# A change to a kernel

A Trainium2 kernel in raw Bass. Each change is traced through the code before it is run; then its result is given, and at the end why.

## The inputs

From the reference program:

~~~python
D_MODEL = 1024
BATCH = 1
SEQ = 256
DEPTH = 2
CTX_LEN = 256
GRID_W = 64
N_HEADS = 8
HEAD_DIM = 64
ATT_W = N_HEADS * HEAD_DIM
WIN_ROWS = 8
WIN_COLS = 16
HY_W = 512
HY_ORDER = 2
HY_SHORT = 3
HY_EMB = 33
HY_BANDS = (HY_EMB - 1) // 2
HY_FILT = 64
HY_DECAY_TARGET = 1e-2
HY_FAST_PCT = 0.3
HY_SLOW_PCT = 1.5
HY_MAX_DECAY = math.log(HY_DECAY_TARGET) / HY_FAST_PCT
HY_MIN_DECAY = math.log(HY_DECAY_TARGET) / HY_SLOW_PCT
HY_DECAY_SHIFT = 0.05
PROJ_W = 3 * ATT_W + 3 * HY_W + 2 * D_MODEL
D_FF = 2816
N_EXPERTS = 8
TOP_K = 2
N_DENSE = (DEPTH + 1) // 2
N_MOE = DEPTH // 2
N_MOD = 6
EPS = 1e-6
kernel_name = "hybrid_na_hyena_moe_dit_block"
_drawn_inputs = setup_inputs
def setup_inputs(seed: int = 0) -> dict:
    key = jax.random.key(seed)
    ks = jax.random.split(key, 32)
    f32 = jnp.float32
    def nrm(k, shape, s):
        return s * jax.random.normal(k, shape, f32)
    D = D_MODEL
    return {
        'x': nrm(ks[0], (BATCH, SEQ, D), 1.0),
        'c': nrm(ks[1], (BATCH, D), 1.0),
        'ctx': nrm(ks[2], (BATCH, CTX_LEN, D), 1.0),
        'c_ctx': nrm(ks[3], (D,), 1.0),
        'w_mod': nrm(ks[4], (DEPTH, D, N_MOD * D), 0.5 * D ** -0.5),
        'b_mod': nrm(ks[5], (DEPTH, N_MOD * D), 0.02),
        'norm1_g': 1.0 + nrm(ks[6], (DEPTH, D), 0.02),
        'norm2_g': 1.0 + nrm(ks[7], (DEPTH, D), 0.02),
        'w_in': nrm(ks[8], (DEPTH, D, PROJ_W), D ** -0.5),
        'rpb': nrm(ks[9], (DEPTH, N_HEADS, 2 * WIN_ROWS - 1, 2 * WIN_COLS - 1), 0.1),
        'hy_conv_w': nrm(ks[10], (DEPTH, HY_SHORT, 3 * HY_W), HY_SHORT ** -0.5),
        'hy_conv_b': nrm(ks[11], (DEPTH, 3 * HY_W), 0.02),
        'hy_w1': nrm(ks[12], (DEPTH, HY_EMB, HY_FILT), HY_EMB ** -0.5),
        'hy_b1': nrm(ks[13], (DEPTH, HY_FILT), 0.1),
        'hy_w2': nrm(ks[14], (DEPTH, HY_FILT, HY_FILT), HY_FILT ** -0.5),
        'hy_b2': nrm(ks[15], (DEPTH, HY_FILT), 0.1),
        'hy_w3': nrm(ks[16], (DEPTH, HY_FILT, HY_ORDER * HY_W), 0.05 * HY_FILT ** -0.5),
        'hy_freq': 1.0 + nrm(ks[17], (DEPTH, 2, HY_FILT), 0.02),
        'hy_bias': nrm(ks[18], (DEPTH, HY_ORDER, HY_W), 0.5),
        'w_pa': nrm(ks[19], (DEPTH, ATT_W, D), ATT_W ** -0.5),
        'w_pb': nrm(ks[20], (DEPTH, HY_W, D), HY_W ** -0.5),
        'w_o': nrm(ks[21], (DEPTH, D, D), D ** -0.5),
        'ffn_w1': nrm(ks[22], (N_DENSE, D, D_FF), D ** -0.5),
        'ffn_w3': nrm(ks[23], (N_DENSE, D, D_FF), D ** -0.5),
        'ffn_w2': nrm(ks[24], (N_DENSE, D_FF, D), D_FF ** -0.5),
        'moe_router': nrm(ks[25], (N_MOE, D, N_EXPERTS), D ** -0.5),
        'moe_w1': nrm(ks[26], (N_MOE, N_EXPERTS, D, D_FF), D ** -0.5),
        'moe_w3': nrm(ks[27], (N_MOE, N_EXPERTS, D, D_FF), D ** -0.5),
        'moe_w2': nrm(ks[28], (N_MOE, N_EXPERTS, D_FF, D), D_FF ** -0.5),
        'final_g': 1.0 + nrm(ks[29], (D,), 0.02),
    }
def setup_inputs(seed=0):
    import zlib
    import numpy as np
    out = dict(_drawn_inputs(seed))
    spreads = {}
    factors = {'norm1_g': 6.966,
     'norm2_g': 15.917,
     'rpb': 48.185,
     'hy_conv_b': 8.0,
     'hy_b1': 3.435,
     'hy_b2': 2.899,
     'hy_freq': 8.0,
     'final_g': 8.87}
    for name, (base, spread) in spreads.items():
        noise = np.random.default_rng([zlib.crc32(name.encode()), seed]).standard_normal(out[name].shape)
        drawn = base * np.exp(spread * noise) if base else spread * noise
        out[name] = __import__('jax').numpy.asarray(drawn.astype(out[name].dtype))
    for name, factor in factors.items():
        out[name] = (out[name] * factor).astype(out[name].dtype)
    return out
~~~

## The kernel

This version passes the check below. Parts that the changes do not touch are left out, as marked.

~~~python
import math
from contextlib import ExitStack
import numpy as np
import concourse.bass as bass
from concourse import mybir
F32 = mybir.dt.float32
R32 = mybir.dt.float32r
U32 = mybir.dt.uint32
ALU = mybir.AluOpType
ACT = mybir.ActivationFunctionType
AX = mybir.AxisListType.X
P = 128
D = 1024
DK = D // P
L = 256
TOK = 2 * L
PROJ = 5120
ATT_W, HY_W = 512, 512
# ... lines 19 to 28 left out
BINS = 128
HALF = 64
# ... lines 31 to 50 left out
SHIFT1, SCALE1, GATE1, SHIFT2, SCALE2, GATE2 = range(6)
CAP, GRP = 96, 32
ROUNDS = 3
FF_W = (256, 256, 192)
# ... lines 55 to 58 left out
GATHERS = ((0, 1), (2, 3, 4), (5, 6, 7))
# ... lines 60 to 63 left out
for e_ in range(8):
    SEQ += [(e_, "up1", 0), (e_, "up3", 0)] + [(e_ - 1, "down", 2)] * (e_ > 0)
    SEQ += [(e_, "up1", 1), (e_, "up3", 1), (e_, "down", 0), (e_, "up1", 2), (e_, "up3", 2), (e_, "down", 1)]
SEQ.append((7, "down", 2))
def units_of(kind, r):
    return 3 if kind == "down" and r == 2 else 4
FIRST = {s_: sum(units_of(*q_[1:]) for q_ in SEQ[:i_]) for i_, s_ in enumerate(SEQ)}
N_EXPERT_UNITS = sum(units_of(*q_[1:]) for q_ in SEQ)
def unit_bases():
    base, n = [{}, {}], 0
    for l in range(2):
        stages = [("u", U_U), ("qkv", QKV_U), ("merge", MERGE_U), ("wo", WO_U)]
        if l == 0:
            stages += [("up", UP_U), ("down", DOWN_U)]
# ... lines 78 to 81 left out
def build(nc, t, out):
    base, n_units = unit_bases()
    top = ExitStack()
    with top:
# ... lines 86 to 91 left out
        def part_of(name, spec=None, **sizes):
            a = SMALL_AT[name]
            ap = small[:, a:a + dict(SMALL)[name]]
            return ap.rearrange(spec, **sizes) if spec else ap
# ... lines 96 to 116 left out
        PS = top.enter_context(nc.psum_tensor("psum", [P, 8, 512], F32))
# ... lines 118 to 124 left out
        HH = sb(st, "h_hi", [P, DK, TOK], R32)
        HL = sb(st, "h_lo", [P, DK, TOK], R32)
        def place(name, kb, shape, dt=F32):
            with ExitStack() as here:
                if kb:
                    sb(here, "gap_" + name, [P, int(kb * 256)])
                return sb(here, name, shape, dt)
        spec = place("filter_spectra", 0, [BINS, 2, 5, HY_W])
        dftf = place("dft_forward", 20, [P, 2, 4 * BINS])
        dfti = place("dft_inverse", 24, [BINS, 3, L])
# ... lines 135 to 137 left out
        arg = place("sine_argument", 37, [P, 2, L])
        turns = place("sine_turns", 39, [P, L])
        spart = place("sine_part", 40, [P, L])
        act0 = place("filter_act0", 41, [P, L])
        mrow0 = place("first_rows", 42, [P, BLK])
# ... lines 143 to 149 stand in the diff
        fw3s = [fw3[:], mring[:, 0, 0:2 * HY_W].rearrange("p (o c) -> p o c", o=2)]
        mslots = [place("mod0_units_a", 84, [P, 2048]), place("mod0_units_b", 92, [P, 2048]),
                  place("mod0_units_c", 51, [P, 2048])]
        mslot1, mslot2 = place("mod0_units_d", 27, [P, 2048]), place("mod0_units_e", 59, [P, 2048])
        mslots_late = [place(f"mod0_units_late{n}", kb, [P, 2048]) for n, kb in enumerate((0, 8, 16, 28))]
        VT = place("tokens_major", 51, [P, 2, HY_W])
        Y = place("product_spectrum", 59, [BINS, 3, HY_W])
        pt = place("product_terms", 75, [BINS, 2, HY_W])
# ... lines 158 to 164 left out
        S = place("scores", 75, [P, 2, TOK])
# ... lines 166 to 224 left out
        evac = sem("evac")
# ... lines 226 to 234 left out
        f_pe, f_po, f_ac, f_dv = (sem("f_" + s) for s in ("pe", "po", "ac", "dv"))
# ... lines 236 to 259 left out
        z_d, z_yh, z_yl, z_c = (sem("z_" + s) for s in ("down", "yh", "yl", "copy"))
# ... lines 261 to 273 left out
        evb, n = [{}, {}], 0
        for l in range(2):
            n += 2 * (l == 0)
            for name, count in (("u", U_U), ("qkv", QKV_U), ("merge", 0), ("wo", WO_U)) + \
                    ((("up", 0), ("down", DK)) if l == 0 else ()):
                evb[l][name] = n
# ... lines 280 to 286 stand in the diff
        items_before = [0, 16, 32, 48, 56]
        def unit_at(g, e, kind, r):
            return N_EXPERT_UNITS * g + FIRST[e, kind, r]
        def done_at(g, e, kind, r):
            return unit_at(g, e, kind, r) + units_of(kind, r)
        def y_before(g, e):
# ... lines 293 to 307 left out
        def up_out(bank, w):
            return PS[:, bank:bank + 2, :].rearrange("p b (r f) -> p (b r) f", f=BLK)[:, 0:ROUNDS, 0:w]
        def part_out(bank, r, w):
            return PS[:, bank + r // 2, r % 2 * BLK:r % 2 * BLK + w]
        block = top.enter_context(nc.Block())
        @block.sync
        def _(sp):
# ... lines 315 to 326 left out
            for l in range(2):
                b = base[l]
                if l == 0:
# ... lines 330 to 334 left out
                    sp.dma_start(dftks[0][:], t["dftk"]).then_inc(tap_in[0], 16)
# ... lines 336 to 358 left out
                for first, gate, proj in ((0, OFF_GB, 4), (8, OFF_GA, 0)):
                    for i in range(4):
                        free(b["merge"] + first + 2 * i)
                        load(0, 0, raw[:, 0, :], unit(t["w_in"][l], gate // BLK + i))
                        free(b["merge"] + first + 2 * i + 1)
# ... lines 364 to 372 left out
                if l == 0:
# ... lines 374 to 377 left out
                    def down_loads(i):
                        for s in range(2):
                            free(b["down"] + 2 * i + s)
# ... lines 381 to 416 left out
        def _(pool):
# ... lines 418 to 436 left out
            for l in range(2):
                if l == 1:
                    load(decays[1][:], t["decay"], tap_in[1])
                    load(dftks[1][:], t["dftk"], tap_in[1])
                    pool.wait_ge(unit_done, base[0]["down"])
# ... lines 442 to 462 left out
        def _(act):
            A = nc.scalar.activation
            def hi(u, s, half, n=2048):
# ... lines 466 to 468 left out
                A(WH[:, s, 0:n], raw[:, s, 0:n], ACT.Copy).then_inc(hi_done, 1)
            def gate_hi(u, i, j):
# ... lines 471 to 476 left out
                A(to, of, ACT.Copy).then_inc(hi_done if j else half_hi, 1)
# ... lines 478 to 480 left out
            def norm_square(q, k):
                c0 = norm_c0[q]
                if q >= 4:
                    if k >= 4:
                        act.wait_ge(n_pe, 8 * q + k - 3)
                    A(last_square(k), X[:, k, L:TOK], ACT.Square).then_inc(n_sq, 1)
# ... lines 487 to 489 left out
                elif 8 * q + k >= 2:
                    act.wait_ge(n_pe, 8 * q + k - 1)
                slot = k % 2
                A(sq[:, slot, c0:TOK], X[:, k, c0:TOK], ACT.Square).then_inc(n_sq, 1)
            def root_table():
                A(unused[:], eps[:, 0:1], ACT.Sqrt)
            def norm_root(q):
                c0 = norm_c0[q]
                act.wait_ge(n_pe, 8 * q + 8)
                A(rs[:, c0:TOK], PS[:, 0 if q >= 4 else 7, c0:TOK], ACT.Sqrt, bias=eps[:, 0:1], scale=1.0 / D).then_inc(n_rt, 1)
            def norm_hi(q, shift, hh, first=0, count=2 * DK):
                mb = MCH * (q // 2) + shift * DK
                streams = range(1 if q == 3 else 0, 2)
                todo = [(k, s) for k in range(DK) for s in streams]
                for j in range(first, min(first + count, len(todo))):
                    k, s = todo[j]
                    it = items_before[q] + j
                    act.wait_ge(n_t, it + 1)
                    dst = hh[:, k, 0:L] if q == 3 else hh[:, k, s * L:(s + 1) * L]
# ... lines 509 to 516 stand in the diff
            def filter_sine(j):
                act.wait_ge(f_po, j + 1)
                A((act0, act1)[j][:], arg[:, j, :], ACT.Sin).then_inc(f_ac, 1)
            conv_items = 0
            att_n = att_q = 0
            for l in range(2):
                b = base[l]
                c0 = 0 if l == 0 else L
                if l == 0:
# ... lines 526 to 535 left out
                    act.wait_ge(setup_done, 3)
                    A(svec[:, :, 0:2], cvec, ACT.Silu).then_inc(s_ready, 1)
                    act.wait_ge(x_in[1], 16)
                    for k in range(4, 6):
                        norm_square(0, k)
                    filter_sine(1)
# ... lines 542 to 565 stand in the diff
                    act.wait_ge(unit_done, b["u"] + n + 1)
                    for j in range(2):
                        m = 2 * n + j
                        A((UV, *UX)[m // 4][:, m % 4, c0:TOK], PS[:, 2 * (n % 2) + j, c0:TOK], ACT.Identity,
                          bias=cb[:, l, m:m + 1], scale=cw[:, l, 1, m:m + 1]).then_inc(c_ac, 1)
                def qkv_hi(n):
# ... lines 572 to 576 left out
                for o in range(2):
                    for s in range(l, 2):
# ... lines 579 to 582 left out
                        for c in range(2):
                            last = A(VT[:, c, :], PS[:, 4 + c, :], ACT.Copy)
# ... lines 585 to 587 left out
                        if o == 1:
                            act.wait_ge(y_z, n + 1)
                            A(OHH[:, :, s * L:(s + 1) * L], zt[:, :, :], ACT.Copy).then_inc(y_hi, 1)
# ... lines 591 to 596 left out
                A(V[:, 2:4, :], PS[:, 2:4, :], ACT.Copy).then_inc(evac, 1)
# ... lines 598 to 601 left out
                def probs_out(m):
# ... lines 603 to 606 left out
                    A(PTS[n // 2 % 2][:, n % 2, 0:width], PS[:, 6, 0:width], ACT.Copy).then_inc(a_pt, 1)
                def heads_out(qc):
                    act.wait_ge(a_on, att_q + 1)
                    A(OAH[:, :, qc * P:(qc + 1) * P], ON[:].rearrange("p (c q) -> p c q", c=4),
                      ACT.Copy).then_inc(a_hi, 1)
                for m in range(len(steps) + 4):
# ... lines 613 to 616 left out
                    if r == sig_at and i < 4:
                        act.wait_ge(unit_done, b["merge"] + 2 * i + 1)
                        act.wait_ge(g_part, 4 * l + i)
                        A(sq[:, :, c0:TOK], PS[:, 0:2, c0:TOK], ACT.Tanh, scale=0.5).then_inc(g_sig, 1)
                    if m < len(steps):
                        n, width = att_n + m, TOK if steps[m][0] >= 2 else L
                        act.wait_ge(a_sc, n + 1)
                        A(S[:, n % 2, 0:width], S[:, n % 2, 0:width], ACT.Exp, bias=nmax[:, n % 32:n % 32 + 1],
# ... lines 625 to 634 left out
                for i in range(4):
# ... lines 636 to 644 left out
                    sg, bank = sgs[i % 2], 4 * (i % 2)
                    A(sg[:, :, c0:TOK], PS[:, bank:bank + 2, c0:TOK], ACT.Tanh, scale=0.5).then_inc(m_sig, 1)
                    merge_hi(8 + 2 * i + 3)
                    act.wait_ge(m_sum, 4 * l + i + 1)
                    A(MH[:, 2 * i:2 * i + 2, c0:TOK], sg[:, :, c0:TOK], ACT.Identity, scale=0.5).then_inc(m_hi, 1)
                act.wait_ge(n_lo, items_before[2 * l + 1])
                root_table()
                for n in range(WO_U):
                    if l == 0 or n < 2:
                        hi(b["wo"] + n + 2, n % 2, b["wo"] // 2 + (n + 2) // 2)
                    act.wait_ge(evac, evb[l]["wo"] + n + 1)
                    for k in range(2 * n, 2 * n + 2):
                        norm_square(2 * l + 1, k)
                norm_root(2 * l + 1)
                if l == 0:
                    norm_hi(1, SHIFT2, HH)
                    act.nop().then_inc(up_silu, 1)
                    with act.Fori(0, NB) as i:
# ... lines 663 to 665 left out
                        A(sq[:, :, :], PS[:, 0:2, :], ACT.Silu).then_inc(up_silu, 1)
                        ahead_loop(b["up"], i, 2, 1)
                        act.wait_ge(up_mid, i + 2)
                        A(MDH[:, bass.ds(2 * i, 2), :], sq[:, :, :], ACT.Copy).then_inc(up_hi, 1)
                    act.wait_ge(up_lo, NB + 1)
                    root_table()
                    for m in range(DK):
# ... lines 673 to 675 left out
                        act.wait_ge(evac, evb[0]["down"] + m + 1)
# ... lines 677 to 680 left out
            def tokens_hi(hf):
                for c in range(2):
                    act.wait_ge(h_tr, 2 * hf + c + 1)
                    A(HTH[:, c, hf * 512:(hf + 1) * 512], PS[:, HTB[2 * hf + c], :], ACT.Copy).then_inc(h_ev, 1)
# ... lines 685 to 687 left out
            A(gt[:, :, 1:2], gt[:, :, 0:1], ACT.Exp).then_inc(r_ev, 1)
            def experts(g):
                def gathered(i):
                    for j in range(0, GATHER_STEPS[i], 2):
                        act.wait_ge(g_pe, gather_steps_before(g, i) + j + 1)
                        A(*gather_out(i, j), ACT.Copy).then_inc(g_act, 1)
                def silu(e, r):
# ... lines 695 to 698 left out
                    A(sil[:, :, 0:FF_W[r]], up_out(0, FF_W[r]), ACT.Silu).then_inc(e_silu, 1)
                def turned(e, r):
                    n = ROUNDS * (NE * g + e) + r
                    act.wait_ge(e_tr, 2 * n + 1)
                    if r:
                        act.wait_ge(e_use, done_at(g, e, "down", r - 1))
                    elif e:
                        act.wait_ge(e_use, done_at(g, e - 1, "down", 2))
                    of = PS[:, 6, 0:ROUNDS * P].rearrange("p (r j) -> p r j", r=ROUNDS)
                    A(midT[:, 0:3, :], of[:, :, 0:CAP], ACT.Copy)
                    A(midT[:, 3, :].rearrange("p (r j) -> p r j", r=ROUNDS), of[:, :, CAP:P], ACT.Copy).then_inc(e_t0, 1)
                def product_out(e):
                    act.wait_ge(e_use, done_at(g, e, "down", 2))
# ... lines 712 to 715 left out
                    A(YO[0:CAP, 0:3 * BLK].rearrange("p (r f) -> p r f", r=3), up_out(4, BLK)[0:CAP], ACT.Copy).then_inc(e_y0, 1)
                def weighted(e):
# ... lines 718 to 722 left out
                    A(YH[0:CAP, :], YO[0:CAP, :], ACT.Identity, scale=wslot[0:CAP, e:e + 1]).then_inc(e_yh, 1)
                def last_weighted():
# ... lines 725 to 728 left out
                    A(YH[0:CAP, 0:2 * BLK], PS[0:CAP, 4, :], ACT.Identity, scale=w).then_inc(z_yh, 1)
                    act.wait_ge(e_use, done_at(g, e, "down", 2))
                    A(YH[0:CAP, 2 * BLK:3 * BLK], PS[0:CAP, 5, 0:BLK], ACT.Identity, scale=w).then_inc(z_yh, 1)
                    act.wait_ge(z_c, g + 1)
                    A(YH[0:CAP, 3 * BLK:D], YO[0:CAP, 3 * BLK:D], ACT.Identity, scale=w).then_inc(z_yh, 1)
                def scatter_turned():
                    for q in range(4):
                        act.wait_ge(p_tr, 4 * g + q + 1)
                        A(selT[0:CAP, 2 * q:2 * q + 2, :], PS[0:CAP, 6 + q % 2, :].rearrange("p (e t) -> p e t", e=2), ACT.Copy).then_inc(p_selT, 1)
                    act.wait_ge(p_wpe, g + 1)
                    A(wslot[0:CAP, :], PS[0:CAP, 7, 0:NE], ACT.Copy).then_inc(p_w, 1)
# ... lines 740 to 757 left out
            def last_norm(q, g):
# ... lines 759 to 761 left out
                norm_root(q)
# ... lines 763 to 770 left out
        def _(dve):
# ... lines 772 to 775 left out
            def sine_argument(j):
                dve.wait_ge(f_ac, 2 * j + 1)
# ... lines 778 to 787 left out
            def gate_lo(u, i, j):
# ... lines 789 to 792 left out
                low, of, high = (w.rearrange("p (k j f) -> p k j f", j=2, f=P)[:, :, j, :]
                                 for w in (WL[:, 0, :], raw[:, 0, :], WH[:, 0, :].bitcast(F32)))
                TT(low, of, high, ALU.subtract).then_inc(lo_done if j else half_lo, 1)
# ... lines 796 to 812 left out
            def norm_lo(q, shift, scale, hh, hl):
# ... lines 814 to 816 left out
                first = items_before[q]
                def low(j):
                    k, s = todo[j]
                    it = first + j
# ... lines 821 to 824 left out
                for j, (k, s) in enumerate(todo):
                    it = first + j
                    if j >= 2:
                        dve.wait_ge(n_hi if q == 3 else n_lo, it - 1)
                    STT(sq[:, it % 2, 0:L], X[:, k, s * L:(s + 1) * L], scale[:, k, s:s + 1],
                        rs[:, s * L:(s + 1) * L], ALU.mult, ALU.mult).then_inc(n_t, 1)
                    if j and q < 3:
                        low(j - 1)
                if q < 3:
                    low(len(todo) - 1)
# ... lines 835 to 837 left out
            dve.sem_inc(evac, 2)
            dve.wait_ge(setup_done, 3)
            conv_items = conv_c = 0
            att_n = att_q = 0
            for l in range(2):
                b = base[l]
# ... lines 844 to 850 stand in the diff
                            TT(tapss[l][:, o, pc, :], PS[:, 2 * l + 2 * o + pc, :], decays[l][:, pc, o, :],
                               ALU.mult).then_inc(f_dv, 1)
                def norm_scale(scale, which, g):
                    for s in range(2):
                        link(STT(scale[:, :, s], mod[:, MCH * l + which * DK:MCH * l + (which + 1) * DK, s], 1.0,
                                 g[:, l, :], ALU.add, ALU.mult))
# ... lines 857 to 873 left out
                norm_lo(2 * l, SHIFT1, na1, HH, HL)
                if l == 0:
                    lo(1, 1)
                for n in range(U_U):
# ... lines 878 to 888 left out
                    last.then_inc(evac, 1)
# ... lines 890 to 896 left out
                dve.wait_ge(evac, evb[l]["qkv"])
                def qk_out(n):
                    dve.wait_ge(unit_done, b["qkv"] + n + 1)
                    first = c0 if n < 2 else 0
                    V_.tensor_copy(QK[:, 2 * n:2 * n + 2, first:TOK],
                                   PS[:, 2 * (n % 2):2 * (n % 2) + 2, first:TOK]).then_inc(evac, 1)
                for o in range(2):
                    for s in range(l, 2):
                        n = conv_items
                        units = QK_AT[l][n - 4 * l]
                        F = spec[:, o]
# ... lines 908 to 942 left out
                def v_out(half):
                    dve.wait_ge(unit_done, b["qkv"] + QKV_U)
                    dve.wait_ge(y_lo, conv_c)
                    V_.tensor_copy(V[:, 2 * half:2 * half + 2, :], PS[:, 2 * half:2 * half + 2, :]).then_inc(evac, 1)
# ... lines 947 to 1004 left out
                for i in range(4):
                    u = b["merge"] + 8 + 2 * i
                    sg, bank = sgs[i % 2], 4 * (i % 2)
# ... lines 1008 to 1020 left out
                for n in range(WO_U):
# ... lines 1022 to 1028 left out
                    last.then_inc(evac, 1)
# ... lines 1030 to 1032 left out
                if l == 0:
# ... lines 1034 to 1047 left out
                    for m in range(DK):
# ... lines 1049 to 1055 left out
                        dve.wait_ge(unit_done, b["down"] + 2 * m + 2)
# ... lines 1057 to 1060 left out
                        last.then_inc(evac, 1)
# ... lines 1062 to 1106 left out
            def experts(g):
# ... lines 1108 to 1119 left out
                def turned(e, r):
                    n = ROUNDS * (NE * g + e) + r
                    dve.wait_ge(e_tr, 2 * n + 2)
                    if r:
                        dve.wait_ge(e_use, done_at(g, e, "down", r - 1))
                    elif e:
                        dve.wait_ge(e_use, done_at(g, e - 1, "down", 2))
# ... lines 1127 to 1132 left out
                def weighted(e):
                    dve.wait_ge(e_use, done_at(g, e, "down", 2))
# ... lines 1135 to 1151 left out
                def last_weighted():
                    e = NE - 1
                    w = wslot[0:CAP, e:e + 1]
                    def low(of, cols):
# ... lines 1156 to 1165 left out
                    dve.wait_ge(e_use, done_at(g, e, "down", 2))
# ... lines 1167 to 1213 left out
        def _(pe):
            MM, TR = nc.tensor.matmul, nc.tensor.transpose
            def mm3(o, wh, wl, xh, xl, first, last):
                MM(o, wh, xh, start=first, stop=False)
                MM(o, wh, xl, start=False, stop=False)
                return MM(o, wl, xh, start=False, stop=last)
# ... lines 1220 to 1231 left out
            def norm_sums(q, ks=range(DK)):
                c0 = norm_c0[q]
                for k in ks:
                    if k < pooled[q] - 1:
                        continue
                    if k == pooled[q] - 1:
                        pe.wait_ge(n_add, adds_before[q] + pooled[q] - 1)
                        MM(PS[:, 7, c0:TOK], ones[:], square_sum(q), start=True, stop=False).then_inc(n_pe, pooled[q])
                        continue
                    pe.wait_ge(n_sq, 8 * q + k + 1)
                    MM(PS[:, 0 if q >= 4 else 7, c0:TOK], ones[:], last_square(k) if q >= 4 else sq[:, k % 2, c0:TOK], start=k == 0, stop=k == DK - 1).then_inc(n_pe, 1)
            def mod_units(l, i):
# ... lines 1244 to 1246 left out
                for k in range(DK):
                    for n in range(MRING):
                        if k == 0 and (l, i) == (1, MTRIPS - 1):
                            pe.wait_ge(m2_in[n], 16)
                        elif k == 0 and l:
                            pe.wait_ge(m1_in[n], 16 * (i + 1))
                        elif k == 0 and i:
                            pe.wait_ge(m0_in[n], 16 * i)
                        elif k == 0:
                            pe.wait_ge(m_in[n], 16)
                        last = MM(mod_rows_out(l, i)[n * rows:(n + 1) * rows], svec[:, k, :],
# ... lines 1258 to 1267 left out
            def streamed(q, c0):
                per = (items_before[q + 1] - items_before[q]) // DK
                for k in range(DK):
                    pe.wait_ge(n_lo, items_before[q] + per * (k + 1))
                    for j in range(2):
                        last = mm3(PS[:, j, c0:TOK], WH[:, 0, cols(0, k, j)], WL[:, 0, cols(0, k, j)],
                                   HH[:, k, c0:TOK], HL[:, k, c0:TOK], k == 0, k == DK - 1)
                return last
            def hyena_inputs(l):
                for n in range(U_U):
                    ready(base[l]["u"] + n)
                    if n >= 2 or l:
                        pe.wait_ge(evac, evb[l]["u"] + n - 1)
                    if n == 0:
                        streamed(2 * l, L * l).then_inc(unit_done, 1)
                    else:
                        features(n % 2, 2 * (n % 2), L * l, HH, HL).then_inc(unit_done, 1)
                    if l == 0 and 1 <= n < LATE_TRIP - 1:
# ... lines 1286 to 1291 stand in the diff
                for o in range(2):
                    for pc in range(2):
# ... lines 1294 to 1300 stand in the diff
                        pe.wait_ge(f_dv, 4 * l + (4 if l else 2))
                    if l == 0 and q == 2:
                        pe.wait_ge(f_dv, 4)
                    if l and q == 2:
# ... lines 1305 to 1325 stand in the diff
            for l in range(2):
                last = MM(PS[64 * l:64 * l + 64, 6, 0:L], mlp[0:33, FW1_AT + 64 * l:FW1_AT + 64 * l + 64], pos, start=True, stop=True)
            last.then_inc(f_pe, 1)
            pe.wait_ge(setup_done, 3)
            norm_sums(0, range(2))
            pe.wait_ge(f_ac, 2)
            for l in range(2):
                r = slice(64 * l, 64 * l + 64)
                last = MM(PS[r, 6, 0:L], mlp[r, FW2_AT:FW2_AT + 64], act0[r, :], start=True, stop=True)
            last.then_inc(f_pe, 1)
            norm_sums(0, range(2, 6))
            pe.wait_ge(f_ac, 4)
            filter_taps(0)
            norm_sums(0, range(6, DK))
            filter_spectra(0, 0, 2)
            pe.wait_ge(s_ready, 1)
# ... lines 1342 to 1352 stand in the diff
                b = base[l]
                c0 = 0 if l == 0 else L
# ... lines 1355 to 1362 stand in the diff
                    first = c0 if n < 2 else 0
                    if j == 0:
                        ready(b["qkv"] + n)
                        pe.wait_ge(evac, evb[l]["qkv"] + n - 1)
                    for k in range(DK):
                        last = mm3(PS[:, 2 * (n % 2) + j, first:TOK], WH[:, n % 2, cols(n % 2, k, j)], WL[:, n % 2, cols(n % 2, k, j)],
                                   HH[:, k, first:TOK], HL[:, k, first:TOK], k == 0, k == DK - 1)
                    if j == 1:
                        last.then_inc(unit_done, 1)
                pe.wait_ge(evac, evb[l]["u"] + 2)
                for o in range(2):
                    for s in range(l, 2):
# ... lines 1375 to 1388 left out
                        for j in range(2):
                            for g in range(2):
                                f = slice((2 * j + g) * BINS, (2 * j + g + 1) * BINS)
                                for c in range(2):
                                    last = MM(PS[0:BINS, 6 - 2 * j + g, :], dftf[:, c, f], VT[:, c, :], start=c == 0, stop=c == 1)
# ... lines 1394 to 1396 left out
                        for ch in range(4):
                            for g in range(3):
                                last = MM(PS[:, 6 + ch // 2, (ch % 2) * L:(ch % 2 + 1) * L], Y[:, g, ch * P:(ch + 1) * P], dfti[:, g, :],
# ... lines 1400 to 1405 left out
                for n in range(4, QKV_U):
                    ready(b["qkv"] + n)
                    for tc in range(4):
                        if n == 4 and tc % 2 == 0:
                            pe.wait_ge(evac, evb[l]["qkv"] + 3 + tc // 2)
                        for q in range(4):
# ... lines 1412 to 1414 left out
                            MM(PS[:, tc, :], HH[:, k, x_], WH[:, n % 2, w], start=k == 0, stop=False)
                            MM(PS[:, tc, :], HL[:, k, x_], WH[:, n % 2, w], start=False, stop=False)
                            last = MM(PS[:, tc, :], HH[:, k, x_], WL[:, n % 2, w], start=False, stop=k == DK - 1)
# ... lines 1418 to 1421 left out
                def scores(m):
                    if att_n + m:
                        pe.wait_ge(a_sc, att_n + m)
                    for n in (att_n + m, att_n + m + 1):
# ... lines 1426 to 1428 left out
                        MM(PS[:, 4 + n % 2, 0:width], QK[r, h // 2, qc * P:(qc + 1) * P], QK[r, 4 + h // 2, 0:width],
# ... lines 1430 to 1439 left out
                def attend(m):
# ... lines 1441 to 1445 left out
                    for kc in range(nk):
                        for j in range(2):
                            last = MM(PS[j * HD:(j + 1) * HD, 7, h * HD:h * HD + P], V[:, kc, (h + j) * HD:(h + j + 1) * HD],
# ... lines 1449 to 1456 left out
                def gate_b(t_):
# ... lines 1458 to 1461 left out
                    if r == 0:
                        pe.wait_ge(g_sig, 4 * l + i)
                        if i == 0:
                            pe.wait_ge(evac, evb[l]["merge"])
# ... lines 1466 to 1519 left out
                for i in range(4):
                    u, bank = b["merge"] + 8 + 2 * i, 4 * (i % 2)
# ... lines 1522 to 1539 left out
                    features(1, bank + 2, c0, OAH, OAL, range(4)).then_inc(unit_done, 1)
                for n in range(WO_U):
                    ready(b["wo"] + n)
                    pe.wait_ge(evac, evb[l]["wo"] + n - 1)
# ... lines 1544 to 1556 left out
                if l == 0:
                    mod_units(0, LATE_TRIP)
                    ready(b["up"])
                    pe.wait_ge(evac, evb[0]["wo"] + WO_U)
                    streamed(1, 0).then_inc(unit_done, 1)
                    def up_second(i):
                        ready(b["up"] + 2 * i + 1)
                        pe.wait_ge(up_mid, i + 1)
                        features(1, 2, 0, HH, HL).then_inc(unit_done, 1)
                    up_second(0)
                    mod_turn(0, LATE_TRIP)
                    with pe.Fori(1, NB) as i:
                        ready(b["up"] + 2 * i)
                        pe.wait_ge(up_silu, i + 1)
                        features(0, 0, 0, HH, HL).then_inc(unit_done, 1)
                        up_second(i)
                    pe.wait_ge(up_silu, NB + 1)
                    for m in range(DK):
                        pe.wait_ge(evac, evb[l]["down"] + m - 1)
# ... lines 1576 to 1609 left out
            MM(PS[:, 5, NE:2 * NE], ones[:], msk[:, 0, :], start=False, stop=True, skip_group_check=True).then_inc(r_rank, 1)
            MM(PS[:, 4, 0:NE], ones[:], msk[:, 0, :], start=True, stop=False)
            MM(PS[:, 4, 0:NE], ones[:], msk[:, 1, :], start=False, stop=True).then_inc(r_cnt, 1)
            pe.wait_ge(h_ev, 2)
            pe.wait_ge(h_lo, 2)
            def experts(g):
                def gather(i):
                    first, n = GATHERS[i][0], len(GATHERS[i])
                    kp, before = DK // GATHER_STEPS[i], gather_steps_before(g, i)
                    for j in range(GATHER_STEPS[i]):
# ... lines 1620 to 1624 left out
                        elif i:
                            pe.wait_ge((e_t0, e_t1)[j % 2], ROUNDS * (NE * g + first - 1) + 2)
# ... lines 1627 to 1635 left out
                def up(e, kind, r):
                    n, m = unit_at(g, e, kind, r), ROUNDS * (NE * g + e) + r
                    w, bank = FF_W[r], (0, 2)[kind == "up3"]
# ... lines 1639 to 1656 left out
                def turn(e, r):
                    n = ROUNDS * (NE * g + e) + r
                    pe.wait_ge(e_mid, n + 1)
                    for h in range(2):
# ... lines 1661 to 1671 left out
                        else:
                            end, half = slice(P, FF_W[2]), P // 2
# ... lines 1674 to 1680 left out
                def down(e, r):
# ... lines 1682 to 1720 left out
                def scatter(e, rs_):
# ... lines 1722 to 1724 left out
                    for r in rs_:
# ... lines 1726 to 1729 left out
                        elif e < NE - 1:
                            pe.wait_ge(sc_ev, 4 * E + r - 1)
                        for j in range(2):
                            f = 2 * r + j
                            o = PS[:, scatter_bank(e, r), j * L:(j + 1) * L]
                            MM(o, YH[0:CAP, f * P:(f + 1) * P], selT[0:CAP, e, :], start=True, stop=False)
                            ins = MM(o, YL[0:CAP, f * P:(f + 1) * P], selT[0:CAP, e, :], start=False, stop=True)
                        ins.then_inc(sc_pe, 1)
                def scatter_turn():
# ... lines 1739 to 1749 left out
                    for e in range(NE):
                        for c in range(2):
                            ins = MM(PS[0:CAP, 7, e:e + 1], sel[:, c, e, :].bitcast(F32), wex[:, c, e:e + 1], start=c == 0, stop=c == 1)
# ... lines 1753 to 1759 left out
                for e in range(NE):
# ... lines 1761 to 1764 left out
                    if e:
                        down(e - 1, 2)
# ... lines 1767 to 1773 left out
                    down(e, 0)
# ... lines 1775 to 1781 left out
                    down(e, 1)
# ... lines 1783 to 1805 left out
def tables():
    pos = np.arange(L, dtype=np.float32)
    bands = np.linspace(1e-4, 15.0, 16, dtype=np.float32)
    ang = (np.float32(2.0 * math.pi / L) * pos[:, None] * bands[None, :]).astype(np.float32)
    feats = np.concatenate([(pos / (L - 1))[:, None], np.cos(ang), -np.sin(ang)], axis=-1)
# ... lines 1811 to 1813 left out
    nbins = NFFT // 2
    j = np.arange(L)[:, None].astype(np.float64)
    k = np.arange(nbins)[None, :]
    w = 2 * np.pi / NFFT
    re, im = np.cos(w * j * k), -np.sin(w * j * k)
# ... lines 1819 to 1829 stand in the diff
    iim = np.where(kk == 0, np.cos(np.pi * n), -2 * np.sin(w * kk * n)) / NFFT
    inv = np.concatenate([ire[low], iim[low], ire[high], iim[high]], axis=0).reshape(3, BINS, L)
    c = np.arange(P) % GRID
    start = np.clip(c - WIN // 2, 0, GRID - WIN)[:, None]
    col = np.arange(GRID)[None, :]
    mask = np.where((col >= start) & (col < start + WIN), 0.0, NEG)
    f = np.float32
    chunks = lambda a: np.ascontiguousarray(a.reshape(2, P, -1).transpose(1, 0, 2)).astype(f)
    return {
        "posT": np.ascontiguousarray(feats.T).astype(f),
        "decay": np.ascontiguousarray(decay.reshape(2, P, 2, HY_W).transpose(1, 0, 2, 3)).astype(f),
        "dftf": chunks(fwd), "dftk": chunks(fil),
# ... lines 1842 to 1844 left out
        "iota": np.tile(np.arange(ROUNDS * CAP, dtype=f), (P, 1)),
    }
def kernel(**inputs):
# ... lines 1848 to 1850 left out
    def features_first(v, lead):
        v = v.reshape(*v.shape[:-1], v.shape[-1] // P, P)
        return np.moveaxis(v, -1, 0)
    def neighbours(rpb):
        half, col = np.divmod(np.arange(P), GRID)
        row, key = np.divmod(np.arange(6 * GRID), GRID)
        away = np.clip(key[None, :] - col[:, None] + WIN - 1, 0, RPB_C - 1)
        return np.moveaxis(rpb[:, :, row[None, :] + 5 - half[:, None], away], 1, 2)
    def units(w, rows, cols):
        r, c = w.shape[-2] // (rows * P), w.shape[-1] // cols
        w = w.reshape(-1, r, rows, P, c, cols)
        return w.transpose(0, 4, 1, 3, 2, 5).reshape(-1, c * r, P, rows * cols)
    def expert_up(w, first, width):
        n = (w.shape[-1] - first) // width // 4 if width == BLK else 1
        w = w[:, :, first:first + 4 * n * width].reshape(NE, DK // 2, 2, P, n, 4, width)
        return w.transpose(0, 4, 1, 3, 2, 5, 6).reshape(NE, n * DK // 2, P, 8 * width)
    def expert_rest(w):
        wide = w[:, :, 8 * BLK:10 * BLK].reshape(NE, D, 4, P)
        tail = w[:, :, 10 * BLK:].reshape(NE, D, 4, P // 2)
        return expert_up(np.concatenate([wide, tail], axis=3).reshape(NE, D, 4 * FF_W[2]), 0, FF_W[2])
    def expert_down(w):
        w = w.reshape(NE, FK, P, D)
        order = [8 * r + 2 * c + h for r in range(2) for h in range(2) for c in range(4)] + list(range(16, FK))
        return w[:, order].reshape(NE, FK // 2, 2, P, D).transpose(0, 1, 3, 2, 4).reshape(NE, FK // 2, P, 2 * D)
    w_in = units(a["w_in"], DK, BLK).reshape(2, PROJ // BLK, P, 2048)
    w_in[:, 4:6] = units(a["w_in"][:, :, 2 * ATT_W:3 * ATT_W], 4, ATT_W).reshape(2, 2, P, 2048)
    tab = tables()
    arrays = {
        "x_all": np.concatenate([a["ctx"][0], a["x"][0]]).T.reshape(DK, P, TOK).transpose(1, 0, 2),
        "small": np.concatenate([v.reshape(P, -1) for v in (
# ... lines 1881 to 1884 left out
            np.moveaxis(a["moe_router"][0].reshape(DK, P, NE), 1, 0))], axis=1).astype(np.float32),
        "mlp": np.concatenate([np.pad(tab["posT"], ((0, P - 33), (0, 0))),
                               np.pad(np.concatenate(list(a["hy_w1"]), axis=1), ((0, P - 33), (0, 0))),
                               a["hy_w2"].reshape(P, 64),
                               np.stack([a["hy_b1"], a["hy_freq"][:, 0], a["hy_b2"], a["hy_freq"][:, 1]], axis=-1).reshape(P, 4)],
                              axis=1),
        "w_mod": units(a["w_mod"], DK, BLK), "w_in": w_in, "rpb": neighbours(a["rpb"]),
        "hy_w3": a["hy_w3"].reshape(P, 2, HY_W),
        "w_o": units(a["w_o"], DK, BLK), "w_pab": units(np.concatenate([a["w_pa"], a["w_pb"]], axis=2), 4, BLK),
# ... lines 1894 to 1907 left out
~~~

## The check

Each version is built for the chip and then run in the instruction-level simulator with its race detector on. The run must end, and the outputs must be finite and agree with the reference within bounds. A version can fail by a data race, a semaphore race, a deadlock, NaN or inf, wrong values, a read of memory that it has not written, or a refusal by the build. The simulator fills memory that was never written with NaN and refuses most reads of bytes that still belong to an earlier tile.

## Change 1, to the kernel above

~~~diff
--- before.py
+++ after.py
@@ -143,7 +143,7 @@
         def mod_rows(l, i):
             return mrow if l or 2 <= i < LATE_TRIP else mrow0[:]
         decays = [place("decay0", 59, [P, 2, 2, HY_W]), place("decay1", 88, [P, 2, 2, HY_W])]
-        dftks = [place("dft_filter0", 79, [P, 2, 9 * HALF]), place("dft_filter1", 96, [P, 2, 9 * HALF])]
+        dftks = [place("dft_filter0", 79, [P, 2, 7 * HALF]), place("dft_filter1", 96, [P, 2, 7 * HALF])]
         taps = place("filter_taps", 67, [P, 2, 2, HY_W])
         tapss = [taps[:], decays[1][:].rearrange("p c o w -> p o c w")]
         fw3 = place("filter_w3", 75, [P, 2, HY_W])
@@ -280,7 +280,7 @@
                 n += count
         att_steps = [[(qc, h) for qc in range(2 * l, 4) for h in range(HEADS)] for l in range(2)]
         def spectrum_bank(l, q):
-            return (q + 2) % 8 if l else (0, 1, 2, 3, 6, 7)[q % 6]
+            return q + 2 if l else (0, 1, 2, 3, 6, 7)[q]
         norm_c0 = [0, 0, 0, L, L, L]
         pooled = [0, 6, 6, 6, 0, 0]
         adds_before = [sum(c - 1 for c in pooled[:q] if c) for q in range(6)]
@@ -509,8 +509,20 @@
                     A(dst, sq[:, it % 2, 0:L], ACT.Identity,
                       bias=mod[:, mb + k, s:s + 1]).then_inc(n_hi, 1)
             def spectrum_out(l, q):
-                act.wait_ge(f_pe, 11 * l + 4 + q)
-                A(spec[:, q // 5, q % 5, :], PS[:, spectrum_bank(l, q), :], ACT.Copy).then_inc(f_ac, 1)
+                act.wait_ge(f_pe, 7 * l + 4 + q)
+                o, g = q // 3, q % 3
+                bins = PS[:, spectrum_bank(l, q), :]
+                if g == 0:
+                    A(spec[:, o, 2, :], bins, ACT.Copy)
+                    A(spec[:, o, 0, :], bins, ACT.Copy).then_inc(f_ac, 1)
+                elif g == 1:
+                    A(spec[:, o, 1, :], bins, ACT.Identity, scale=dftks[l][:, 0, 6 * HALF:6 * HALF + 1])
+                    A(spec[0:1, o, 2, :], bins[0:1, :], ACT.Copy).then_inc(f_ac, 1)
+                else:
+                    A(spec[0:HALF, o, 3, :], bins[0:HALF, :], ACT.Copy)
+                    A(spec[HALF:BINS, o, 3, :], bins[0:HALF, :], ACT.Copy)
+                    A(spec[0:HALF, o, 4, :], bins[HALF:BINS, :], ACT.Copy, scale=-1.0)
+                    A(spec[HALF:BINS, o, 4, :], bins[HALF:BINS, :], ACT.Copy).then_inc(f_ac, 1)
             def filter_arg(j):
                 act.wait_ge(f_pe, j + 1)
                 A(arg[:, j, :], PS[:, 6, 0:L], ACT.Identity, bias=mlp[:, FB_AT + 2 * j:FB_AT + 2 * j + 1]).then_inc(f_ac, 1)
@@ -542,24 +554,23 @@
                     for k in range(6, DK):
                         norm_square(0, k)
                     norm_root(0)
-                    for q in range(5):
+                    for q in range(4):
                         spectrum_out(0, q)
                     hi(0, 0, 0)
-                    for q in range(5, 7):
-                        spectrum_out(0, q)
+                    early = 4
+                else:
+                    spectrum_out(l, 0)
+                    norm_root(2)
+                    for q in range(1, 3):
+                        spectrum_out(l, q)
+                    early = 3
+                for q in range(early, 6):
+                    norm_hi(2 * l, SHIFT1, HH, 2 * (q - early), 2)
+                    spectrum_out(l, q)
+                norm_hi(2 * l, SHIFT1, HH, 2 * (6 - early), 6)
+                if l == 0:
                     hi(1, 1, 0)
-                    early = 7
-                else:
-                    for q in range(2):
-                        spectrum_out(l, q)
-                    norm_root(2)
-                    for q in range(2, 5):
-                        spectrum_out(l, q)
-                    early = 5
-                for q in range(early, 10):
-                    spectrum_out(l, q)
-                    norm_hi(2 * l, SHIFT1, HH, 2 * (q - early), 2)
-                norm_hi(2 * l, SHIFT1, HH, 2 * (10 - early))
+                norm_hi(2 * l, SHIFT1, HH, 2 * (9 - early))
                 for n in range(U_U):
                     u = b["u"] + n + 2
                     hi(u, n % 2, u // 2)
@@ -844,7 +855,7 @@
                 c0 = 0 if l == 0 else L
                 ns = 2 - l
                 def decayed(l):
-                    dve.wait_ge(f_pe, 11 * l + 3)
+                    dve.wait_ge(f_pe, 7 * l + 3)
                     dve.wait_ge(tap_in[l], 16 * 3)
                     for o in range(2):
                         for pc in range(2):
@@ -1286,6 +1297,8 @@
                         mod_turn(0, 1 + n)
                     if l == 0 and n < LATE_TRIP - 2:
                         mod_units(0, 2 + n)
+                    if n == 0:
+                        pe.wait_ge(f_ac, 4 + 6 * l + 4 - 2 * l)
             def filter_taps(l):
                 pe.wait_ge(tap_in[l], 16 * 3)
                 r = slice(64 * l, 64 * l + 64)
@@ -1294,7 +1307,7 @@
                         last = MM(PS[:, 2 * l + 2 * o + pc, :], act1[r, pc * P:(pc + 1) * P], fw3s[l][r, o, :],
                                   start=True, stop=True)
                 last.then_inc(f_pe, 1)
-            def filter_spectra(l, first=0, end=10):
+            def filter_spectra(l, first=0, end=6):
                 for q in range(first, end):
                     bank = spectrum_bank(l, q)
                     if q == 0:
@@ -1305,21 +1318,10 @@
                         norm_sums(2, [DK - 1])
                     if bank == 7:
                         pe.wait_ge(n_rt, 2 * l + 1)
-                    if l and q == 6:
-                        pe.wait_ge(evac, evb[0]["down"] + DK)
-                    reuse = 8 if l else 6
-                    if q >= reuse:
-                        pe.wait_ge(f_ac, 10 * l + 5 + q - reuse)
-                    o, g = q // 5, q % 5
+                    o, g = q // 3, q % 3
                     for c in range(2):
-                        if g == 3:
-                            for h in range(2):
-                                last = MM(PS[h * HALF:(h + 1) * HALF, bank, :], dftks[l][:, c, 6 * HALF:7 * HALF], tapss[l][:, o, c, :],
-                                          start=c == 0, stop=c == 1)
-                        else:
-                            f = 7 * HALF if g == 4 else g * BINS
-                            last = MM(PS[:, bank, :], dftks[l][:, c, f:f + BINS], tapss[l][:, o, c, :],
-                                      start=c == 0, stop=c == 1)
+                        last = MM(PS[:, bank, :], dftks[l][:, c, g * BINS:(g + 1) * BINS], tapss[l][:, o, c, :],
+                                  start=c == 0, stop=c == 1)
                     last.then_inc(f_pe, 1)
             pe.wait_ge(mlp_in, 16)
             pos = mlp[0:33, POS_AT:POS_AT + L]
@@ -1342,11 +1344,10 @@
             mod_units(0, 0)
             filter_spectra(0, 2, 3)
             mod_turn(0, 0)
-            filter_spectra(0, 3, 6)
             mod_units(0, 1)
-            filter_spectra(0, 6, 7)
+            filter_spectra(0, 3, 4)
             mod_turn(0, 1)
-            filter_spectra(0, 7)
+            filter_spectra(0, 4)
             conv_items = 0
             att_n = att_q = 0
             for l in range(2):
@@ -1355,8 +1356,10 @@
                 pe.wait_ge(md_out, MTRIPS * 2 - 1 if l else 2)
                 if l:
                     filter_spectra(l)
-                pe.wait_ge(f_ac, 10 * l + 14)
+                if l == 0:
+                    pe.wait_ge(f_ac, 4 + 2)
                 hyena_inputs(l)
+                pe.wait_ge(f_ac, 4 + 6 * (l + 1))
                 pe.wait_ge(dft_in, 16 * 2 * (l + 1))
                 pe.wait_ge(md_out, MTRIPS * 2 - 1 if l else LATE_TRIP)
                 def qk_half(n, j):
@@ -1819,11 +1822,10 @@
     nyq = np.cos(np.pi * j[:, 0])
     imn = im.copy()
     imn[:, 0] = nyq
-    ren = re[:, :BINS].copy()
-    ren[:, 0] = nyq
     low, high = slice(0, BINS), slice(BINS, nbins)
     fwd = np.concatenate([re[:, low], imn[:, low], re[:, high], im[:, high], im[:, high], re[:, high]], axis=1)
-    fil = np.concatenate([re[:, low], (im * (k > 0))[:, low], ren, re[:, high], -im[:, high], im[:, high]], axis=1)
+    past_dc = np.repeat(np.arange(L) > 0, HALF).reshape(L, HALF)
+    fil = np.concatenate([re[:, low], imn[:, low], re[:, high], im[:, high], past_dc], axis=1)
     n = (np.arange(L) + L // 2)[None, :]
     kk = np.arange(nbins)[:, None]
     ire = np.where(kk == 0, 1.0, 2 * np.cos(w * kk * n)) / NFFT
~~~

### Trace

1. The diff, hunk by hunk.
 - `dftks`: last dimension 9*64 to 7*64, at 79 and 96 KB.
 - `spectrum_bank`: layer 0 uses 0,1,2,3,6,7 for q = 0..5; layer 1 uses q+2 = 2..7.
 - `spectrum_out`: `f_pe` target 7l+4+q; two to four ACT copies fill `spec` slots 0 to 4, with one `f_ac` increment.
 - ACT main sequence: reorders `spectrum_out`, `hi` and `norm_hi`.
 - `decayed`: `f_pe` target 7l+3.
 - `hyena_inputs`: a new `f_ac` wait at n == 0.
 - `filter_spectra`: six products, with the `evac` and `reuse` waits removed.
 - PE prologue: new order around `mod_units`.
 - PE layer loop: `f_ac` wait split in two.
 - `tables`: `fil` is now [re low, imn low, re high, im high, past_dc].

2. Table layout. Columns are 0:128 re low, 128:256 imn low, 256:320 re high, 320:384 im high, 384:448 past_dc, in all 448 = 7*64, which matches the tile. `past_dc` row j is (j > 0) in all 64 columns. `chunks` puts row p of chunk 0 at `[p, 0, :]`, so `dftks[l][:, 0, 384:385]` holds 0 on partition 0 and 1 on the others. That is a legal [P,1] scale.

3. Do the five slots keep their old contents? Slot 0 is re low. Slot 1 is imn times the mask, so bin 0 is 0; the old `im * (k > 0)` also gave 0 there. Slot 2 is re low with row 0 replaced by `bins[0:1]` of imn, the Nyquist term, as in the old `ren`. Slot 3 was re high on both halves; both halves now copy `bins[0:HALF]`. Slot 4 was -im high on partitions 0..63 and +im high on 64..127; the new copies take `bins[HALF:BINS]` with scale -1.0 and then plain. All five agree. The Trainium skill gives ACTIVATE as func(scale*in+bias), so Copy with -1.0 is a negation.

4. Operand legality. Starts are partitions 0 and 64 with 64 lanes, and 0 with one lane. Input 64:128 to output 0:64 is a single start address per operand on each side. All is fp32 and PSUM is read by ScalarE. The second write to `spec[0:1, o, 2]` follows the whole-slot write on ACT, with the slot-0 copy and an `f_pe` wait between them; the skill describes the ScalarE queue as strict FIFO. No other engine comes between.

5. Counts. `f_pe`: 2 from the filter MLP, 3 after taps 0, 9 after six spectra, 10 after taps 1, 16 at the end. `decayed(1)` waits for 10, matching. `spectrum_out(0,0)` waits 4, (0,5) waits 9, (1,0) waits 11, (1,5) waits 16, all exact. `f_ac`: 4 from argument and sine steps, 10 after layer 0, 16 after layer 1. PE waits 6, 8, 10 in layer 0 and 12, 16 in layer 1; all reachable.

6. `norm_hi` coverage. Layer 0, early = 4: q=4 items 0-1, q=5 items 2-3, then first 4 count 6 gives 4..9, then first 10 to 15. Layer 1, early = 3: 0-1, 2-3, 4-5, then 6..11, then 12..15. Each gives 16 items once.

7. PSUM banks in layer 0. Taps occupy 0..3; q=0 waits `f_dv` 2 and q=2 waits 4. q=4 takes bank 6, last read by ACT before `f_ac` 4, which PE awaited. q=5 takes bank 7 after `n_rt` 1. `streamed(0, 0)` writes banks 0 and 1: `f_ac` 6 means q=0,1 were copied. n=1 writes banks 2 and 3: `f_ac` 8 means q=2,3 were copied. Could banks 6 and 7 still be pending while the mod trips run? `streamed` at k=7 waits `n_lo` 16, `n_lo` needs the `n_hi` items of ACT, and the last of these are issued after `spectrum_out(0,5)`. So after n=0 all spectra are out.

8. Layer 1. Is the removed `evac` wait for `evb[0]["down"] + DK` still needed? `streamed` at n=0 writes banks 0 and 1, while its own wait is only `evb[1]["u"] - 1`, one short of the total. But PE's q=5 waits `n_rt` 3, and that root needs the square of X chunk 7, updated by the last down evacuation. The first `n_lo` of norm 2 also depends on `rs`. The last evacuation is therefore ordered first. Spectra banks 2..5 wait `f_dv` 8; n=1 banks 2 and 3 wait `f_ac` 12, i.e. q=0,1, right.

9. Deadlock in layer 0. ACT copies q=0..3, then runs `hi(0,0,0)`. q=3 on PE comes after `mod_units(0,1)`, which needs `m0_in`; the sync lines that load that trip are left out. The old `hi(0,0,0)` stood after q=4, which also came after `mod_turn(0,0)`; the only added dependency is the loads for trip 1. `hi(1,1,0)` now follows item 9. DVE runs `norm_lo` before `lo(1, 1)`, and `streamed` reads only slot 0, so no printed cycle forms. ACT stops at `spectrum_out(0,4)` after items 0-1; PE reaches q=4 after `mod_turn(0,1)`, which items 0-1 themselves need.

10. Deadlock in layer 1. ACT waits q=0, then `norm_root(2)` for `n_pe` 24. PE issues the last norm sum at q=2 without waiting on ACT copies; q=5 waits `n_rt` 3, which ACT gives after q=0. It closes.

11. Lifetime of `dftks`. ACT now reads it at q=1 and q=4. PE's `tap_in` wait precedes the `f_pe` ACT awaits, so the bytes are loaded. The overlays at 79 KB whose guards are left out cannot be followed; ACT's last read precedes its final `n_hi`, hence all later units. `spec` readers: PE waits `f_ac` 10 or 16 before the forward DFT, so the DVE products follow.

12. Weighing. Contents, counts, coverage and banks agree. The riskiest access is `streamed` in layer 1 writing banks 0 and 1 with the `evac` wait gone; `pe.wait_ge(n_rt, 2 * l + 1)` closes it. The residue is the unseen mod loads and any unseen `f_pe` or `f_ac` wait. A pass is forecast.

Verdict before the run: it passes the check (chance of passing: 80 in 100).

### Result

The version failed with a data race.

~~~text
RaceCondition: Single-core race (core 0)
WRITE(filter_spectra) without proper synchronization with prior op WRITE(filter_spectra) which is Activation instruction #15, but this WRITE is only synchronized with Activation instructions through #13.
Prior Instruction I-2168 : ACT Activation wait:S[f_pe]>=4 out=[dt.float32@filter_spectra_set+1024:[[5120, 128], [1, 512]]] in=[dt.float32@psum_set:[[4096, 128], [1, 512]], 0, 1, 0] func=ActivationFunctionType.Copy 
Current Instruction I-2172 : ACT Activation out=[dt.float32@filter_spectra_set+1024:[[5120, 1], [1, 512]]] in=[dt.float32@psum_set+512:[[4096, 1], [1, 512]], 0, 1, 0] func=ActivationFunctionType.Copy  update:S[f_ac]++1
~~~

## Trying a fix

The prior instruction waits `f_pe`>=4 and writes all 128 partitions at offset 1024, which is slot 2 of o = 0: the first copy of `spectrum_out(0, 0)`. The current one writes partition 0 at the same offset from PSUM offset 512, bank 1: the row copy of q = 1. Both run on ScalarE. Step 4 took queue order as enough, but the copy of q = 1 waits only for `f_pe` 5. The product behind that waited for no `f_ac` count of q = 0, so ACT is known complete only through #13, not #15. The Nyquist row in slot 2 set this off. A wait on the `f_ac` increment that closes q-1 is needed; before q that count is 4+6l+q. One line in the g == 1 branch covers both orders and layers; the g == 2 copies write disjoint halves.

~~~diff
--- before.py
+++ after.py
@@ -518,4 +518,5 @@
                 elif g == 1:
                     A(spec[:, o, 1, :], bins, ACT.Identity, scale=dftks[l][:, 0, 6 * HALF:6 * HALF + 1])
+                    act.wait_ge(f_ac, 6 * l + 4 + q)
                     A(spec[0:1, o, 2, :], bins[0:1, :], ACT.Copy).then_inc(f_ac, 1)
                 else:
~~~

The waits become 5, 8, 11 and 14. Each is reached by the last copy of the preceding q, which follows its slot-2 copy on ACT, so the row write is ordered after it. ACT waits only on its own earlier increments, so no cycle or changed count arises. The remaining risk is a fault the first one hid: ACT's new reads of `dftks` beside an overlay whose guard is left out, or a PSUM bank reused after the removed waits. Chance of passing: 83 in 100.

The patched version passed the check.

The run confirms that the one added wait cures the reported race, and that the increment may stay on the slot-0 copy: it follows the slot-2 copy on ACT, and the check accepts it as covering both. It does not separate the waits of the two orders and layers. The patched version was not run on a chip. The row copy can no longer overlap the preceding q's copies; all of the change is kept.

## Why change 1 failed

The rule, as the failing and passing runs show it: issue order on ScalarE does not order two overlapping writes; a wait on a semaphore that covers the first write does. The products of `mm3`, which TensorE accumulates in one PSUM region with no wait between them, pass the check, so the rule is not about them. Before the change no byte of a slot was written twice within a layer, so these writes needed no ordering there.

Harm on a chip is not shown by these runs: two whole copies lie between the two writes.

The trace in hindsight. Step 4 reached the pair and closed it wrongly: "the skill describes the ScalarE queue as strict FIFO". Queue order was taken as completion of the earlier write without a check. The step's other support, "an `f_pe` wait between them", names a semaphore that PE raises; it would cover ACT's own copy only if PE had waited for that copy first, and no printed PE wait does. Step 4 also left out the slot-1 copy that lies between the writes.

The printed code showed the gap: `spectrum_out` has no wait on `f_ac`, although ACT raises that semaphore after each q. The VectorE page reports stale data between consecutive operations of one engine, with a ScalarE accumulator case too; that is read-after-write, and one operation of VectorE in between removed the stale data there, so it does not prove harm here. It does show that queue order alone is not completion. Step 12 carried the error on: its residue does not include the pair that raced.

The `f_ac` and `f_pe` totals and the `norm_hi` ranges recount correctly.

To carry over. When a change makes an engine other than TensorE write the same bytes twice, require a wait on a semaphore that covers the first write, or an explicit drain, before the second; for the race detector FIFO issue on such an engine does not count, and a wait on another engine's product counts only as far as that engine itself waited for the first write.
